# A change to a kernel

A Trainium2 kernel in Tile. Each change is traced through the code before it is run; then its result is given, and at the end why.

## The inputs

From the reference program:

~~~python
D_MODEL = 1024
BATCH = 1
SEQ = 256
DEPTH = 2
HEAD_DIM = 64
ROPE_DIM = HEAD_DIM // 4
ROPE_THETA = 500000.0
NORM_EPS = 1e-6
ATTN_SCALE = HEAD_DIM ** -0.5
NEG_INF = -1e30
FORCE_SCORE = 1e4
Q_CHUNK = 128
A_HEADS = 6
A_WIDTH = A_HEADS * HEAD_DIM
A_PATTERNS = ((128, 1), (512, 4), (2048, 16))
A_BLOCK = 128
B_HEADS = 4
B_WIDTH = B_HEADS * HEAD_DIM
CMP_BLOCK = 32
CMP_STRIDE = 16
CMP_HIDDEN = 128
SEL_BLOCK = 64
SEL_TOP = 16
WIN_SIZE = 512
WIN_BLOCK = 128
C_HEADS = 4
C_WIDTH = C_HEADS * HEAD_DIM
MOBA_BLOCK = 256
MOBA_TOP = 3
MOBA_Q_CHUNK = 64
IN_SIZES = (A_WIDTH, A_WIDTH, A_WIDTH, A_WIDTH,
            B_WIDTH, HEAD_DIM, HEAD_DIM, HEAD_DIM, HEAD_DIM, HEAD_DIM, HEAD_DIM, 3 * B_HEADS, B_WIDTH,
            C_WIDTH, C_WIDTH, C_WIDTH, C_WIDTH,
            D_MODEL, D_MODEL, D_MODEL)
IN_WIDTH = sum(IN_SIZES)
kernel_name = 'hybrid_dilated_nsa_moba_block'
_drawn_inputs = setup_inputs
def setup_inputs(seed: int = 0) -> dict:
    key = jax.random.key(seed)
    ks = jax.random.split(key, 20)
    def nrm(k, shape, fan_in):
        return jax.random.normal(k, shape, jnp.float32) * fan_in ** -0.5
    def gain(k, shape):
        return 1.0 + 0.05 * jax.random.normal(k, shape, jnp.float32)
    return {
        'x': jax.random.normal(ks[0], (BATCH, SEQ, D_MODEL), jnp.float32),
        'positions': jnp.broadcast_to(jnp.arange(SEQ, dtype=jnp.int32)[None, :], (BATCH, SEQ)),
        'norm_g': gain(ks[1], (DEPTH, D_MODEL)),
        'w_in': nrm(ks[2], (DEPTH, D_MODEL, IN_WIDTH), D_MODEL),
        'q_norm_a': gain(ks[3], (DEPTH, HEAD_DIM)),
        'k_norm_a': gain(ks[4], (DEPTH, HEAD_DIM)),
        'q_norm_b': gain(ks[5], (DEPTH, HEAD_DIM)),
        'k_norm_b': gain(ks[6], (DEPTH, HEAD_DIM)),
        'q_norm_c': gain(ks[7], (DEPTH, HEAD_DIM)),
        'k_norm_c': gain(ks[8], (DEPTH, HEAD_DIM)),
        'cmp_pos': 0.1 * jax.random.normal(ks[9], (DEPTH, CMP_BLOCK, HEAD_DIM), jnp.float32),
        'cmp_k_w1': nrm(ks[10], (DEPTH, CMP_BLOCK * HEAD_DIM, CMP_HIDDEN), CMP_BLOCK * HEAD_DIM),
        'cmp_k_w2': nrm(ks[11], (DEPTH, CMP_HIDDEN, HEAD_DIM), CMP_HIDDEN),
        'cmp_v_w1': nrm(ks[12], (DEPTH, CMP_BLOCK * HEAD_DIM, CMP_HIDDEN), CMP_BLOCK * HEAD_DIM),
        'cmp_v_w2': nrm(ks[13], (DEPTH, CMP_HIDDEN, HEAD_DIM), CMP_HIDDEN),
        'w_br_a': nrm(ks[14], (DEPTH, A_WIDTH, D_MODEL), A_WIDTH),
        'w_br_b': nrm(ks[15], (DEPTH, B_WIDTH, D_MODEL), B_WIDTH),
        'w_br_c': nrm(ks[16], (DEPTH, C_WIDTH, D_MODEL), C_WIDTH),
        'w_out': nrm(ks[17], (DEPTH, D_MODEL, D_MODEL), D_MODEL),
    }
def setup_inputs(seed=0):
    import zlib
    import numpy as np
    out = dict(_drawn_inputs(seed))
    spreads = {}
    factors = {'norm_g': 3.184,
     'q_norm_a': 8.0,
     'k_norm_a': 8.0,
     'q_norm_b': 8.0,
     'k_norm_b': 8.0,
     'q_norm_c': 8.0,
     'k_norm_c': 8.0,
     'cmp_pos': 4.378}
    for name, (base, spread) in spreads.items():
        noise = np.random.default_rng([zlib.crc32(name.encode()), seed]).standard_normal(out[name].shape)
        drawn = base * np.exp(spread * noise) if base else spread * noise
        out[name] = jnp.asarray(drawn.astype(out[name].dtype))
    for name, factor in factors.items():
        out[name] = (out[name] * factor).astype(out[name].dtype)
    return out
~~~

## The kernel

This version passes the check below. Parts that the changes do not touch are left out, as marked.

~~~python
import math
from contextlib import ExitStack
import numpy as np
import concourse.bass as bass
import concourse.tile as tile
from concourse import mybir
from concourse._compat import with_exitstack
F32 = mybir.dt.float32
F32R = mybir.dt.float32r
I32 = mybir.dt.int32
BF16 = mybir.dt.bfloat16
AF = mybir.ActivationFunctionType
ALU = mybir.AluOpType
AX = mybir.AxisListType
PSUM = bass.MemoryType.PSUM
P = 128
S = 256
D = 1024
L = 2
KT = D // P
HD = 64
EPS = 1e-6
BIG = 1e30
NCMP = 15
QA, KA, VA, ZA = 0, 384, 768, 1152
QB, KCB, VCB, GB, ZB = 1536, 1792, 1856, 2176, 2188
QC, KC, VC, ZC = 2444, 2700, 2956, 3212
GATE = 3468
C_ID, C_MC, C_MA, C_MX, C_RV, C_END = 0, 128, 512, 896, 928, 930
F_FR, F_PI, F_GN, F_PO, F_END = 0, 16, 96, 104, 106
# ... lines 31 to 45 left out
def freq_array():
    f = np.float32(500000.0) ** (-np.arange(8, dtype=np.float32) / np.float32(8))
    c = np.zeros((P, F_GN), np.float32)
    c[:, :F_PI] = np.tile(f, 2)[None]
    c[:, F_PI:] = np.repeat(np.array(inv_two_pi_parts(), np.float32), 16)[None]
    return c
WO = ((0, 3), (3, 6), (6, 8))
FIRST = [("b0", 0, 0), ("b0", 0, 1)]
def weight_blocks():
    out = []
    for l in range(L):
        def cols(key, *rs):
            for h in range(2):
                out.append(((key, l, h), [('w_in', l, 4 * h, 4 * h + 4, rs)]))
        cols("b0", (QB, QB + 320))
        cols("b1", (VCB + 64, VCB + 128), (VCB + 192, VCB + 256), (VCB + 128, VCB + 192),
             (VCB + 256, VCB + 320), (VCB, VCB + 64), (GB, GB + 12))
        cols("zb", (ZB, ZB + 256))
        for i in range(3):
            cols(f"a{i}", (QA + 384 * i, QA + 384 * i + 384))
        for i in range(2):
            cols(f"c{i}", (QC + 384 * i, QC + 384 * i + 384))
        cols("za", (ZA, ZA + 384))
        cols("zc", (ZC, ZC + 256))
        def gate(key, c0):
            for i, (k0, k1) in enumerate(WO):
                out.append(((key, l, i), [('w_in', l, k0, k1, ((c0, c0 + 512),))]))
        def branch(b, i):
            out.append((("br" + b, l, i), [('w_br_' + b, l, 0, 3 if b == "a" else 2, ((512 * i, 512 * i + 512),))]))
        for z, b in ((1, "b"), (0, "a")):
            for i in range(2):
# ... lines 77 to 82 left out
        for h in range(2):
            for i, (k0, k1) in enumerate(WO):
                out.append((("wo", l, h, i), [('w_out', l, k0, k1, ((512 * h, 512 * h + 512),))]))
    return out
def block_shape(b):
    return sum(p[3] - p[2] for p in b[1]), sum(r[1] - r[0] for r in b[1][0][4])
NPART = 5
def inv_two_pi_parts():
    from fractions import Fraction
    x = Fraction(10 ** 69, 6283185307179586476925286766559005768394338798750211641949889184615632)
    out = []
    for _ in range(NPART):
        q = Fraction(2) ** (math.floor(math.log2(float(x))) - 11)
        v = (x // q) * q
        out.append(float(v))
        x -= v
    return out
@with_exitstack
def hybrid_kernel(ctx, tc, x, fst, norm_g, rowsin, gbin, cw1, cw2, wst, cst, frq, out):
    nc = tc.nc
    V, A, G, T = nc.vector, nc.scalar, nc.gpsimd, nc.tensor
    cp = ctx.enter_context(tc.tile_pool(name="cp", bufs=1))
    wp = ctx.enter_context(tc.tile_pool(name="wp", bufs=1))
    sp = ctx.enter_context(tc.tile_pool(name="sp", bufs=2))
    ps_mm = ctx.enter_context(tc.tile_pool(name="ps_mm", bufs=3, space=PSUM))
    ps_s = ctx.enter_context(tc.tile_pool(name="ps_s", bufs=2, space=PSUM))
    ps_t = ctx.enter_context(tc.tile_pool(name="ps_t", bufs=2, space=PSUM))
    ps_o = ctx.enter_context(tc.tile_pool(name="ps_o", bufs=1, space=PSUM))
    def mmps(name):
        return ps_mm.tile([P, 512], F32, tag="mm", name=name)
    def sps(name):
        return ps_s.tile([P, 512], F32, tag="s", name=name)
    def ops(name):
        return ps_o.tile([P, 512], F32, tag="o", name=name)
    def tps(name):
        return ps_t.tile([P, 512], F32, tag="t", name=name)
    ctx.enter_context(tc.manual_schedule(engines={mybir.EngineType.PE}))
    junk_w = sp.tile([P, 512], F32, tag="f2", bufs=3, name="junk_w")
    V.memset(junk_w[:, 0:P], 1.0)
    halfneg = cp.tile([P, 16], F32, name="halfneg")
    V.memset(halfneg, -0.5)
    warm = cp.tile([P, 1], F32, name="warm")
    A.activation(warm, halfneg[:, 0:1], AF.Sin)
    xr = cp.tile([P, 2, D], F32, name="xr")
    cs = cp.tile([P, C_END], F32, name="cs")
    rows = sp.tile([44, P], F32, tag="pe", bufs=6, name="rows")
    gbc = cp.tile([P, 6, L, 16], F32, name="gbc")
    xv = x.rearrange("b (t p) d -> p (b t) d", p=P)
    fq = cp.tile([P, F_END], F32, name="fq")
    nc.scalar.dma_start(out=fq, in_=frq)
    gn, posi = fq[:, F_GN:F_GN + KT], fq[:, F_PO:F_PO + 2].bitcast(I32)
    first = [sp.tile([P, 4, S + 320], F32, tag=tg, bufs=1, name=f"first{h}") for h, tg in enumerate(("yh", "gt"))]
    GQ = {"a": 0, "b": 1, "c": 2}
    GK = {"a": 3, "b": 4, "c": 5}
    ngb = {}
    def load_ngb(l):
        ngb[l] = sp.tile([P, D], F32, tag="big4", bufs=1, name=f"ngb{l}")
        nc.sync.dma_start(out=ngb[l], in_=norm_g[l].partition_broadcast(P))
    ident = cs[:, C_ID:C_ID + P]
    def behind(d, other):
        tc.add_manual_dep(d.ins, other.ins.name, mybir.DependencyInfo(
            mybir.DependencyClass.NoSync, mybir.DependencyReason.DATA), reason="order of issue")
    AFTER = {"b1": 0, "zb": 1}
    CHUNKS = {FIRST[0]: (1, 1, 2), FIRST[1]: (2, 2)}
    HALVES = ("b0", "b1", "zb", "a0", "a1", "a2", "c0", "c1")
    xdone, xturn, xmid, xadd = {}, {}, {}, {}
    class Stream:
        def __init__(self, ahead):
            self.items, self.done, self.out, self.ahead = weight_blocks(), 0, {}, ahead
            self.dma = self.follow = None
            self.pre = []
            self.pos = {b[0]: i for i, b in enumerate(self.items)}
            self.off, o = [], 0
            for b in self.items:
                kt, n = block_shape(b)
                self.off.append(o)
                o += 0 if b[0] in FIRST else P * kt * n
        def emit(self, i):
            key = self.items[i][0]
# ... lines 162 to 164 left out
            hi = wp.tile([P, 1536], F32R, tag="hi", bufs=5, name="hi_" + nm)
            lo = wp.tile([P, 1536], F32R, tag="lo", bufs=5, name="lo_" + nm)
            hv, lv = [z[:, :m].rearrange("p (k n) -> p k n", k=kt) for z in (hi, lo)]
            self.out[key] = hv, lv
            if key in FIRST:
                st, at = first[key[2]], 0
                for c in CHUNKS[key]:
                    sl, k0 = slice(at, at + c), 4 * key[2] + at
                    self.dma = nc.sync.dma_start(out=st[:, sl], in_=fst[:, k0:k0 + c])
                    for k in range(k0, k0 + c):
                        take_xt(k)
                    self.split(key, hv[:, sl], lv[:, sl], st[:, sl, S:])
                    at += c
                return
            raw = wp.tile([P, 1536], F32, tag="raw", bufs=3, name="raw_" + nm)
            src = wst[o:o + P * m].rearrange("(p m) -> p m", p=P)
            self.dma = nc.sync.dma_start(out=raw[:, :m], in_=src)
            if self.follow is not None:
                behind(self.dma, self.follow)
                self.follow = None
            cuts = (0, kt // 2, kt) if key[0] in HALVES else (0, kt)
            for c0, c1 in zip(cuts, cuts[1:]):
                sl = slice(c0 * n, c1 * n)
                self.split(key, hi[:, sl], lo[:, sl], raw[:, sl])
        def split(self, key, hi, lo, raw):
            a = A.activation(hi, raw, AF.Copy)
            v = V.tensor_tensor(lo, raw, hi.bitcast(F32), ALU.subtract)
            if self.pre:
                behind(v, self.pre.pop(0))
            if key[0] in AFTER and key[1]:
                ready = xdone[key[1], AFTER[key[0]]]
                if key[0] == "b1":
                    ready = xmid[key[1]] if key[2] else (ready[0], xadd[key[1]])
                for d, other in zip((a, v), ready):
                    behind(d, other)
        def get(self, key):
            self.upto(self.pos[key] + 1 + self.ahead)
            return self.out[key]
        def upto(self, want):
            while self.done < min(want, len(self.items)):
                self.emit(self.done)
                self.done += 1
    ws = Stream(2)
    tb = cp.tile([P, 2, 16], F32, name="tb")
    ts = cp.tile([P, 2, 16], F32, name="ts")
    ctab = cp.tile([P, 6, L, 2, 16], F32, name="ctab")
    stab = cp.tile([P, 6, L, 2, 16], F32, name="stab")
    def rope_head():
        n = NPART * 16
        pr, rd = [sp.tile([P, 512], F32, tag="xn", bufs=3, name="rp_" + z) for z in ("pr", "rd")]
        ang, al, tu, r2, posf = [rd[:, o:o + w] for o, w in ((160, 16), (176, 16), (192, 32), (224, 32), (256, 2))]
# ... lines 216 to 230 left out
        def minus_fraction(x, y):
            V.tensor_scalar(y, x, magic, None, ALU.add)
            V.tensor_scalar(y, y, magic, None, ALU.subtract)
            return V.tensor_tensor(x, y, x, ALU.subtract)
# ... lines 235 to 247 left out
    def rope_products():
        gl = gbc.rearrange("p i l d -> p (i l) d")
        cv = ctab.rearrange("p i l t d -> p (i l) t d")
        sv = stab.rearrange("p i l t d -> p (i l) t d")
        n = 6 * L
        def mul(dst, tab, g, w):
            last = V.tensor_tensor(dst, tab.unsqueeze(1).broadcast_to([P, n, 2, w]),
                                     g.unsqueeze(2).broadcast_to([P, n, 2, w]), ALU.mult)
            return last
        mul(cv, tb, gl, 16)
        mul(sv[:, :, :, 0:8], ts[:, :, 0:8], gl[:, :, 8:16], 8)
        ws.pre.append(mul(sv[:, :, :, 8:16], ts[:, :, 8:16], gl[:, :, 0:8], 8))
    gcol = cp.tile([P, 44], F32, name="gcol")
    def gain_columns():
        for r in range(2):
            G.memset(rows[0:12, r * HD:r * HD + 16], 1.0)
        pt = tps("pt_rows")
        T.transpose(pt[:, :44], rows, ident[:44, :44])
        V.tensor_scalar(gcol[:, 0:6], pt[:, 0:6], -0.125, None, ALU.mult)
        V.tensor_copy(gcol[:, 6:44], pt[:, 6:44])
    def gvec(i, l):
        return gcol[:, 2 * i + l:2 * i + l + 1]
    def rstd(ms, n):
        G.tensor_tensor(ms, ms, halfneg[:, :n], ALU.pow)
    xhl = cp.tile([P, KT, 2, S], F32R, name="xhl")
    xh, xl = xhl[:, :, 0], xhl[:, :, 1]
    xstat = {}
    ones = cp.tile([P, P], F32, name="ones")
    V.memset(ones, 1.0)
    r0 = cp.tile([P, 3, 2], F32, name="r0")
    rB = cp.tile([P, S], F32, name="rB")
    pads = [cp.tile([P, 56], F32, name="pad0")]
    dg = sp.tile([P, D], F32, tag="big4", bufs=1, name="dg")
    def take_xt(k):
        xT = first[k // 4][:, k % 4, 0:S]
        A.activation(xh[:, k], xT, AF.Copy, scale=gn[:, k:k + 1])
        v = V.scalar_tensor_tensor(xl[:, k], xT, gn[:, k:k + 1], xh[:, k].bitcast(F32), ALU.mult, ALU.subtract)
        if k == 0:
            behind(v, rope[-1])
    def token_scales():
        ms = sp.tile([P, 2], F32, tag="nx_ss", name="ms0")
        for t in range(2):
            A.activation(dg, xr[:, t], AF.Square, scale=1.0 / 32, accum_out=ms[:, t:t + 1])
        V.tensor_scalar(r0[:, 0], ms, EPS, None, ALU.add)
        G.tensor_tensor(r0[:, 0], r0[:, 0], halfneg[:, :2], ALU.pow)
        V.tensor_scalar(r0[:, 1], r0[:, 0], 0.125, None, ALU.mult)
        V.tensor_scalar(r0[:, 2], r0[:, 0], 0.5, None, ALU.mult)
    def token_row():
        for t in range(2):
            A.activation(dg[:, t * P:(t + 1) * P], ident, AF.Copy, scale=r0[:, 0, t:t + 1])
        pt = tps("pt_rB")
        T.matmul(pt[:, :S], ones, dg[:, :S], start=True, stop=True)
        A.activation(rB, pt[:, :S], AF.Copy)
    def square_x(l, t, h):
        if (l, t) not in xstat:
            xstat[l, t] = sp.tile([P, 2], F32, tag="nx_ss", name=f"nss{l}_{t}")
        junk = sp.tile([P, 512], F32, tag="xn", bufs=3, name=f"junk{l}_{t}_{h}")
        xmid[l] = A.activation(junk, xr[:, t, h * 512:(h + 1) * 512], AF.Square, scale=1.0 / 32, accum_out=xstat[l, t][:, h:h + 1]), None
    xns = {}
    def norm_x(l, t):
        nm = f"{l}_{t}"
        ss = xstat[l, t]
        r = sp.tile([P, 1], F32, tag="nx_r", name="nr" + nm)
        V.scalar_tensor_tensor(r, ss[:, 0:1], EPS, ss[:, 1:2], ALU.add, ALU.add)
        rstd(r, 1)
        for h in range(2):
            xns[t, h] = xn = sp.tile([P, 512], F32, tag="xn", bufs=3, name=f"xn{nm}_{h}")
            sl = slice(h * 512, (h + 1) * 512)
            xmid[l] = xmid[l][0], V.scalar_tensor_tensor(xn, xr[:, t, sl], r, ngb[l][:, sl], ALU.mult, ALU.mult)
    def turn_x(l, t):
        for h in range(2):
            pt = tps(f"ptx{l}_{t}_{h}")
            for j in range(4):
                T.transpose(pt[:, j * P:(j + 1) * P], xns[t, h][:, j * P:(j + 1) * P], ident)
            pv = pt.rearrange("p (k n) -> p k n", k=4)
            dh = xh[:, 4 * h:4 * h + 4, t * P:(t + 1) * P]
            xdone[l, t] = (
                A.activation(dh, pv, AF.Copy),
                V.tensor_tensor(xl[:, 4 * h:4 * h + 4, t * P:(t + 1) * P], pv, dh.bitcast(F32), ALU.subtract))
    def proj_tok(l, key, n, t):
        pt = mmps(f"pj_{key}_{l}_{t}")
        for h in range(2):
            wh, wl = ws.get((key, l, h))
            for j in range(4):
                k = 4 * h + j
                a, b = xh[:, k, t * P:(t + 1) * P], xl[:, k, t * P:(t + 1) * P]
                T.matmul(pt[:, :n], a, wh[:, j], start=(k == 0), stop=False)
                T.matmul(pt[:, :n], a, wl[:, j], start=False, stop=False)
                T.matmul(pt[:, :n], b, wh[:, j], start=False, stop=(k == KT - 1))
            if h == 0:
                ag.step()
        return pt
    def proj_both(l, key, n):
        pts = [sps(f"pj_{key}_{l}_{t}") if (key, t) == ("b1", 1) else mmps(f"pj_{key}_{l}_{t}") for t in range(2)]
        def part(k, z, stop=False):
            w = ws.get((key, l, k // 4))[z]
            for t, pt in enumerate(pts):
                for y in (xh,) if z else (xh, xl):
                    T.matmul(pt[:, :n], y[:, k, t * P:(t + 1) * P], w[:, k % 4], start=(k == 0 and y is xh and not z),
                             stop=stop)
        for k in range(KT):
            part(k, 0)
            if k:
                part(k - 1, 1)
        part(KT - 1, 1, True)
        return pts
    def proj_feat(l, key, f0, nf, nm):
        w = [ws.get((key, l, h)) for h in range(2)]
        pts = []
        for f in range(nf):
            fs = slice((f0 + f) * P, (f0 + f + 1) * P)
            pt = ((sps, tps)[f] if (l, key) == (0, "zb") else mmps)(nm + f"_{f}")
            for k in range(KT):
                wh, wl = w[k // 4]
                T.matmul(pt, wh[:, k % 4, fs], xhl[:, k].rearrange("p i s -> p (i s)"), start=(k == 0), stop=False)
                T.matmul(pt[:, 0:S], wl[:, k % 4, fs], xh[:, k], start=False, stop=(k == KT - 1))
            if f == 0:
                ag.step()
            pts.append(pt)
        return pts
    def norm_rope(l, t, ps, segs, nm):
        n = sum(s[1] for s in segs)
        sq = sp.tile([P, 6, HD + 1], F32, tag="xn", bufs=3, name="sq" + nm)[:, :n]
        V.memset(sq[:, :, HD:], EPS)
        A.activation(sq[:, :, 0:HD], ps.rearrange("p (h d) -> p h d", d=HD), AF.Square,
                     scale=0.125 if l else r0[:, 1, t:t + 1])
        r = sp.tile([P, 6], F32, tag="qr", name="qr" + nm)
        V.tensor_reduce(r[:, :n], sq, AX.X, ALU.add)
        rstd(r[:, :n], n)
        qn = sp.tile([P, 6, HD], F32, tag="qn", bufs=4, name="qn" + nm)
        pv, rv = ps.rearrange("p (h d) -> p h d", d=HD), r[:, :n].unsqueeze(2).broadcast_to([P, n, HD])
        if l:
            V.tensor_tensor(qn[:, :n], pv, rv, ALU.mult)
        else:
            V.scalar_tensor_tensor(qn[:, :n], pv, r0[:, 0, t:t + 1], rv, ALU.mult, ALU.mult)
        E = G
        ra = sp.tile([P, 6, 16], F32, tag="ra", bufs=1, name="ra" + nm)
        rb = sp.tile([P, 6, 16], F32, tag="rb", name="rb" + nm)
        for h0, hn, gi in segs:
            hs = slice(h0, h0 + hn)
            E.tensor_tensor(ra[:, hs], qn[:, hs, 0:16],
                            ctab[:, gi, l, t].unsqueeze(1).broadcast_to([P, hn, 16]), ALU.mult)
            for o in (0, 8):
                E.tensor_tensor(rb[:, hs, o:o + 8], qn[:, hs, 8 - o:16 - o],
                                stab[:, gi, l, t, o:o + 8].unsqueeze(1).broadcast_to([P, hn, 8]), ALU.mult)
        E.tensor_tensor(qn[:, :n, 0:16], ra[:, :n], rb[:, :n], ALU.add)
        return qn
    def plain(l, t):
        return 1.0 if l else r0[:, 0, t:t + 1]
    def half(l, t):
        return 0.5 if l else r0[:, 2, t:t + 1]
    SLS = (slice(0, 128), slice(128, 384))
    class Unit:
        def __init__(self, nm, qT, kT, vv, mask, po, prow, gate=None, first=True, last=True, pre=0, extra=None):
            self.__dict__.update(locals())
        def score(self, t):
            if t == 0:
                self.st = sps("s_" + self.nm)
            c1 = self.pre + 128
            o, n = (0, c1) if t == 0 else (c1, self.pre + 256)
            T.matmul(self.st[:, o:o + n], self.qT[:, t * P:(t + 1) * P], self.kT[:, 0:n], start=True, stop=True)
        def soft(self):
            st, nm, c1 = self.st, self.nm, self.pre + 128
            m = sp.tile([P, 2], F32, tag="m", bufs=6, name="m_" + nm)
            den = sp.tile([P, 2], F32, tag="den", bufs=6, name="den_" + nm)
            pe = sp.tile([P, 384], F32, tag="pe", bufs=6, name="pe_" + nm)
# ... lines 414 to 421 left out
            r = sp.tile([P, 2], F32, tag="r", bufs=6, name="r_" + nm)
# ... lines 423 to 428 left out
        def turn(self):
            pt = tps("pt_" + self.nm)
            for i in range(3):
                T.transpose(pt[:, i * P:(i + 1) * P], self.pe[:, i * P:(i + 1) * P], ident)
            self.pT = self.pe
            A.activation(self.pT, pt[:, :384], AF.Copy)
        def value(self, kt):
            o = self.po()[self.prow:self.prow + 64]
            if kt == 0:
                T.matmul(o[:, 0:256], self.vv(0), self.pT[:, 0:256], start=self.first, stop=False)
            else:
                T.matmul(o[:, 128:256], self.vv(1), self.pT[:, 256:384], start=False, stop=self.last)
    def pair(units):
        def scores():
            for t in range(2):
                for u in units:
                    u.score(t)
            for u in units:
                u.soft()
        def values():
            for kt in range(2):
                for u in units:
                    u.value(kt)
        return [scores] + [u.turn for u in units] + [values]
    class Agenda:
        def __init__(self):
            self.at, self.half, self.due = 0, 0, {}
        def add(self, later, f, rank=0):
            self.due.setdefault(self.at + later, []).append((rank, f))
        def step(self):
            at = self.at if self.half else self.at - 0.5
            for _, f in sorted(self.due.pop(at, []), key=lambda z: z[0]):
                f()
            self.at += self.half
            self.half = 1 - self.half
        def end(self):
            if not self.half:
                self.step()
            self.step()
    ag = Agenda()
    mC, mA = cs[:, C_MC:C_MC + 384], cs[:, C_MA:C_MA + 384]
    cw = {}
    def load_compress(l):
        w1t = sp.tile([P, 2, 16, P], F32, tag="gt", bufs=1, name=f"w1l{l}")
        w2t = sp.tile([HD, 2, 3, HD], F32, tag="w2", bufs=1, name=f"w2l{l}")
        for i in range(2):
            behind(nc.sync.dma_start(out=w1t[:, i], in_=cw1[l, :, i]), ws.dma)
        behind(nc.sync.dma_start(out=w2t, in_=cw2[l]), ws.dma)
        cw[l] = w1t, w2t
    for l in range(L):
        LN = f"l{l}"
        qTb = sp.tile([P, 2, S], F32, tag="qTb", bufs=1, name="qTb" + LN)
        kTb = sp.tile([P, 2, 16 + S], F32, tag="kTb", bufs=1, name="kTb" + LN)
        G.memset(kTb[:, 0, NCMP:16], 0.0)
        kc2 = sp.tile([P, 2, P], F32, tag="kc2", bufs=1, name="kc2" + LN)
        vb = sp.tile([P, 2, 2, HD], F32, tag="vb", bufs=1, name="vb" + LN)
        gs = sp.tile([P, 2, 3, 4], F32, tag="gs", bufs=1, name="gs" + LN)
        vct = sp.tile([NCMP, HD], F32, tag="vct", bufs=1, name="vct" + LN)
        silz = sp.tile([P, 7, S], F32, tag="silz", bufs=1, name="silz" + LN)
        if l == 0:
            pads.append(sp.tile([P, 8], F32, tag="pad1", bufs=1, name="pad1"))
        ogt = [sp.tile([P, 2, n, S], F32R, tag=tg, bufs=1, name=f"og{n}{tg}{LN}")
               for n, tg in ((3, "oga"), (2, "ogb"))]
        where = [(0, 0), (0, 1), (0, 2), (1, 0), (1, 1), (2, 0), (2, 1)]
        def b0(t, pj=None):
            pj = proj_tok(l, "b0", 320, t) if pj is None else pj
            qn = norm_rope(l, t, pj[:, :320], ((0, 4, GQ["b"]), (4, 1, GK["b"])), f"b0{LN}{t}")
            G.tensor_copy(qn[:, 5], qn[:, 4])
            def post():
                pt = tps(f"ptqb{LN}{t}")
                for h in (4, 0, 2):
                    T.transpose(pt[:, h * HD:h * HD + P], qn[:, h:h + 2], ident)
                pv = pt[:, 256:384].rearrange("p (m r) -> p m r", r=2)
                for r in range(2):
                    rs = slice(r * HD, (r + 1) * HD)
                    V.tensor_scalar(kc2[rs, 0, t * HD:(t + 1) * HD], pv[rs, :, r], gvec(GK["b"], l)[rs], None, ALU.mult)
                V.tensor_scalar(qTb[:, :, t * P:(t + 1) * P], pt[:, 0:256].rearrange("p (h n) -> p h n", h=2),
                                gvec(GQ["b"], l), None, ALU.mult)
            return post
        def b1(t, pj=None):
            pj = proj_tok(l, "b1", 332, t) if pj is None else pj
            qn = norm_rope(l, t, pj[:, :128], ((0, 2, GK["b"]),), f"b1{LN}{t}")
            G.tensor_copy(qn[:, 2:6].rearrange("p (i r) d -> p i r d", r=2),
                          qn[:, 0:2].unsqueeze(2).broadcast_to([P, 2, 2, HD]))
            A.activation(vb[:, t].rearrange("p i d -> p (i d)"), pj[:, 128:256], AF.Copy, scale=plain(l, t))
            vcd = sp.tile([P, 2, HD], F32, tag="vcd", bufs=2, name=f"vcd{LN}{t}")
            for i in range(2):
                A.activation(vcd[:, i], pj[:, 256:320], AF.Copy, scale=plain(l, t))
            A.activation(gs[:, t].rearrange("p k h -> p (k h)"), pj[:, 320:332], AF.Tanh, scale=half(l, t))
            def post():
                pt = tps(f"ptkb{LN}{t}")
                T.transpose(pt[:, 256:384], vcd.rearrange("p h d -> p (h d)"), ident)
                for i in range(2):
                    T.transpose(pt[:, i * P:(i + 1) * P], qn[:, 2 + 2 * i:4 + 2 * i], ident)
                pv = pt[:, 256:384].rearrange("p (m r) -> p m r", r=2)
                for r in range(2):
                    rs = slice(r * HD, (r + 1) * HD)
                    V.tensor_copy(kc2[rs, 1, t * HD:(t + 1) * HD], pv[rs, :, r])
                V.tensor_scalar(kTb[:, :, 16 + t * P:16 + (t + 1) * P], pt[:, 0:256].rearrange("p (h n) -> p h n", h=2),
                                gvec(GK["b"], l), None, ALU.mult)
                if t == 1:
                    V.tensor_scalar(gs, gs, 1.0, None, ALU.add)
                    V.tensor_scalar(gs[:, :, 1:3], gs[:, :, 1:3], 0.5, None, ALU.mult)
            return post
        def compress():
            hold = {}
            def blocks():
                bl = sp.tile([P, 2, 16, 16], F32, tag="big4", bufs=1, name="bl" + LN)
                pc = gcol[:, 12 + 16 * l:28 + 16 * l]
                for i in range(2):
                    src = kc2[:, i].rearrange("p (c j) -> p j c", j=8)
                    for hf in range(2):
                        V.tensor_tensor(bl[:, i, 8 * hf:8 * hf + 8, 0:NCMP], src[:, :, hf:hf + NCMP],
                                        pc[:, 8 * hf:8 * hf + 8].unsqueeze(2).broadcast_to([P, 8, NCMP]), ALU.add)
                hold["bl"] = bl
                hold["ph"] = ops("ph" + LN)
                V.memset(hold["ph"][:, 0:HD], 0.0)
            def hidden():
                w1t = cw[l][0]
                bl, ph = hold["bl"], hold["ph"]
                for j in range(16):
                    for q in range(4):
                        T.matmul(ph[32 * q:32 * q + NCMP, 0:HD], bl[:, q // 2, j, 0:NCMP],
                                 w1t[:, q // 2, j, q % 2 * HD:q % 2 * HD + HD], start=(j == 0), stop=(j == 15))
                th = sp.tile([P, HD], F32, tag="cth", bufs=1, name="cth" + LN)
                A.activation(th, ph[:, 0:HD], AF.Tanh, scale=0.5)
                V.scalar_tensor_tensor(th, th, 1.0, ph[:, 0:HD], ALU.add, ALU.mult)
                hold["hh"] = th
            def turn():
                ph = ops("pht" + LN)
                T.transpose(ph[:HD, 0:P], hold["hh"], ident)
                ht = sp.tile([HD, P], F32, tag="cht", bufs=1, name="cht" + LN)
                V.tensor_scalar(ht, ph[:HD, 0:P], 0.5, None, ALU.mult)
                hold["ht"] = ht.rearrange("p (q c) -> p q c", c=32)[:, :, 0:NCMP]
            def result():
                ht, w2t = hold["ht"], cw[l][1]
                p2 = ops("p2" + LN)
                for q in range(2):
                    T.matmul(p2[:, 0:NCMP], w2t[:, q, 0:2].rearrange("p a d -> p (a d)"), ht[:, q],
                             start=(q == 0), stop=(q == 1))
                for q in range(2):
                    T.matmul(p2[:NCMP, HD:P], ht[:, 2 + q], w2t[:, q, 2], start=(q == 0), stop=(q == 1))
                V.tensor_copy(kTb[:, 0, 0:NCMP], p2[:, 0:NCMP])
                V.tensor_copy(vct, p2[:NCMP, HD:P])
            return [blocks, hidden, turn, result]
        pcT = sp.tile([NCMP, 4, S], F32, tag="big4", bufs=1, name="pcT" + LN)
        s1s = {}
        def cmp_scores(h, sc):
            pr, hp = h // 2, h % 2
            if pr not in s1s:
                s1s[pr] = sp.tile([P, 2, 2, NCMP], F32, tag="s1", bufs=2, name=f"s1{pr}{LN}")
            V.tensor_tensor(s1s[pr][:, :, hp], sc, cs[:, C_MX:C_MX + 32].rearrange("p (t c) -> p t c", t=2)[:, :, 0:NCMP],
                            ALU.add)
        def cmp_soft(pr):
            s1 = s1s[pr]
            hs = slice(2 * pr, 2 * pr + 2)
            m1 = sp.tile([P, 2, 2], F32, tag="m1", name=f"m1{pr}{LN}")
            m1b = m1.unsqueeze(3).broadcast_to([P, 2, 2, NCMP])
            V.tensor_reduce(m1, s1, AX.X, ALU.min)
            V.tensor_tensor(s1, s1, m1b, ALU.subtract)
            A.activation(s1, s1, AF.Exp, scale=-1.0)
            V.tensor_reduce(m1, s1, AX.X, ALU.add)
            V.reciprocal(m1, m1)
            V.tensor_tensor(m1, m1, gs[:, :, 0, hs], ALU.mult)
            V.tensor_tensor(m1, m1, cs[:, C_RV:C_RV + 2].unsqueeze(2).broadcast_to([P, 2, 2]), ALU.mult)
            V.tensor_tensor(s1, s1, m1b, ALU.mult)
        def cmp_turn(pr):
            s1 = s1s[pr]
            pt = tps(f"ptc{pr}{LN}")
            for hp in range(2):
                for t in range(2):
                    T.transpose(pt[:NCMP, (2 * hp + t) * P:(2 * hp + t + 1) * P], s1[:, t, hp], ident)
            A.activation(pcT[:, 2 * pr:2 * pr + 2].rearrange("p h s -> p (h s)"), pt[:NCMP], AF.Copy)
        def qk_branch(br, nh, tag, size):
            np_ = nh // 2
            al = sp.tile([P, size], F32, tag=tag, bufs=1, name=f"qkv{br}{LN}")
            n = np_ * S
            qT, kT = [al[:, i * n:(i + 1) * n].rearrange("p (a s) -> p a s", s=S) for i in range(2)]
            vt = al[:, 2 * n:3 * n].rearrange("p (t c) -> p t c", t=2)
            kinds = [("q", h) for h in range(nh)] + [("k", h) for h in range(nh)]
            first_qn = []
            def block(b, t):
                heads = kinds[6 * b:6 * b + 6]
                nv = 6 - len(heads)
                pj = proj_tok(l, f"{br}{b}", 384, t)
                ts_ = slice(t * P, (t + 1) * P)
                if nv:
                    v0 = (6 * b + len(heads) - 2 * nh) * HD
                    A.activation(vt[:, t, v0:v0 + nv * HD], pj[:, len(heads) * HD:384], AF.Copy, scale=plain(l, t))
                if not heads:
                    return None
                segs = []
                for ty, gi in (("q", GQ[br]), ("k", GK[br])):
                    ix = [i for i, z in enumerate(heads) if z[0] == ty]
                    if ix:
                        segs.append((ix[0], len(ix), gi))
                qn = norm_rope(l, t, pj[:, :len(heads) * HD], segs, f"{br}{b}{LN}{t}")
                def post_pair():
                    if t == 0:
                        return
                    pt = tps(f"ptq{br}{b}{LN}")
                    for t_, z in ((0, first_qn[0]), (1, qn)):
                        T.transpose(pt[:, t_ * P:(t_ + 1) * P], z[:, 0:2], ident)
                    ty, hh_ = heads[0]
                    A.activation((qT if ty == "q" else kT)[:, hh_ // 2], pt[:, 0:S], AF.Copy, scale=gvec(segs[0][2], l))
                if len(heads) == 2:
                    if t == 0:
                        first_qn.append(qn)
                    return post_pair
                def post():
                    pt = tps(f"ptq{br}{b}{LN}{t}")
                    for i in range(len(heads) // 2):
                        T.transpose(pt[:, i * P:(i + 1) * P], qn[:, 2 * i:2 * i + 2], ident)
                    for h0, hn, gi in segs:
                        ty, hh_ = heads[h0]
                        dst = (qT if ty == "q" else kT)[:, hh_ // 2:(hh_ + hn) // 2, ts_]
                        A.activation(dst, pt[:, h0 * HD:(h0 + hn) * HD].rearrange("p (h n) -> p h n", n=P),
                                     AF.Copy, scale=gvec(gi, l))
                return post
            return (qT, kT, vt), [(lambda b=b, t=t: block(b, t)) for b in range(3 * nh // 6) for t in range(2)]
        def z_feat(key, f, nf, i):
            pts = proj_feat(l, key, f, nf, f"pz{key}{f}{LN}")
            pz = sp.tile([P, 2 * S], F32, tag="f2", bufs=3, name=f"zs{key}{f}{LN}")[:, :nf * S]
            for j, pt in enumerate(pts):
                zj = pz[:, j * S:(j + 1) * S]
                A.activation(zj, pt[:, S:2 * S], AF.Copy)
                V.tensor_tensor(zj, pt[:, 0:S], zj, ALU.add)
            if l == 0:
                G.tensor_tensor(pz.rearrange("p (f s) -> p f s", s=S), pz.rearrange("p (f s) -> p f s", s=S),
                                rB.unsqueeze(1).broadcast_to([P, nf, S]), ALU.mult)
            tz = sp.tile([P, 2 * S], F32, tag="f2", bufs=3, name=f"tz{key}{f}{LN}")
            A.activation(tz[:, :nf * S], pz, AF.Tanh, scale=0.5)
            V.scalar_tensor_tensor(silz[:, i:i + nf].rearrange("p f s -> p (f s)"), tz[:, :nf * S], 1.0, pz,
                                   ALU.add, ALU.mult)
        def gate_tok(key, dst):
            pg = {}
            def part(i):
                wh, wl = ws.get((key, l, i))
                for t in range(2):
                    if i == 0:
                        pg[t] = mmps(f"pg{key}{t}{LN}")
                    for k in range(*WO[i]):
                        a, b = xh[:, k, t * P:(t + 1) * P], xl[:, k, t * P:(t + 1) * P]
                        w = k - WO[i][0]
                        T.matmul(pg[t], a, wh[:, w], start=(k == 0), stop=False)
                        T.matmul(pg[t], a, wl[:, w], start=False, stop=False)
                        T.matmul(pg[t], b, wh[:, w], start=False, stop=(k == KT - 1))
                    if i == 2:
                        A.activation(dst()[:, t], pg[t], AF.Tanh, scale=half(l, t))
                    if t == 0:
                        ag.step()
            return [lambda i=i: part(i) for i in range(3)]
        def finish(po, i):
            og = sp.tile([P, 2 * S], F32, tag="f2", bufs=3, name=f"og{i}{LN}")[:, :S]
            V.tensor_tensor(og, po[:, 0:S], silz[:, i], ALU.mult)
            b, k = where[i]
            A.activation(ogt[b][:, 0, k], og, AF.Copy)
            V.tensor_tensor(ogt[b][:, 1, k], og, ogt[b][:, 0, k].bitcast(F32), ALU.subtract)
        def pair_out(nm):
            hold = []
            def get():
                if not hold:
                    hold.append(ops(nm))
                return hold[0]
            return get
        def attn_b():
            out_ = []
            both = pair_out(f"pob{LN}")
            for i in (1, 0):
                for pr in range(2):
                    po = lambda pr=pr: both()[:, pr * S:(pr + 1) * S]
                    pre = 0 if i else 16
                    st = pair([Unit(f"b{h}{i}{LN}", qTb[h % 2 * HD:h % 2 * HD + HD, pr],
                                    kTb[h % 2 * HD:h % 2 * HD + HD, i, 16 - pre:], lambda kt, i=i: vb[:, kt, i], mC,
                                    po, h % 2 * HD, gate=gs[:, :, 1 + i, h], first=(i == 1 and pr == 0), last=False,
                                    pre=pre, extra=None if i else (lambda sc, h=h: cmp_scores(h, sc)))
                               for h in (2 * pr, 2 * pr + 1)])
                    if i == 0:
                        def s0(f=st[0], pr=pr):
                            f()
                            cmp_soft(pr)
                        def s2(f=st[-1], po=po, pr=pr):
                            f()
                            for hq in range(2):
                                T.matmul(po()[hq * HD:hq * HD + HD, 0:S], vct, pcT[:, 2 * pr + hq],
                                         start=False, stop=(pr == 1))
                            if pr:
                                for q in range(2):
                                    finish(both()[:, q * S:(q + 1) * S], 3 + q)
                        st = [s0] + st[1:3] + [lambda pr=pr: cmp_turn(pr), s2]
                    out_.append(st)
            return out_
        def attn(br, qkv, nh, mask, f0):
            qT, kT, vt = qkv
            out_ = []
            for pr in range(nh // 2):
                po = pair_out(f"po{br}{pr}{LN}")
                st = pair([Unit(f"{br}{h}{LN}", qT[h % 2 * HD:h % 2 * HD + HD, pr], kT[h % 2 * HD:h % 2 * HD + HD, pr],
                                lambda kt, h=h: vt[:, kt, h * HD:(h + 1) * HD], mask, po, h % 2 * HD)
                           for h in (2 * pr, 2 * pr + 1)])
                def end(f=st[-1], po=po, pr=pr):
                    f()
                    finish(po(), f0 + pr)
                out_.append(st[:-1] + [end])
            return out_
        ag.__init__()
        def piece(fill, due=None):
            post = fill()
            if post is not None:
                ag.add(due - ag.at, post)
            ag.end()
        def task(start, st, lags):
            later = start - ag.at
            ag.add(later, st[0], 3)
            for lag, f in zip(lags, st[1:]):
                ag.add(later + lag, f, 2 if f is st[-1] else 1)
        def zb():
            z_feat("zb", 0, 2, 3)
        if l == 0:
            junk = tps("junk")
            for _ in range(9):
                T.matmul(junk[:, 0:P], junk_w[:, 0:P], junk_w[:, 0:P], start=True, stop=True)
            ws.ahead = 0
            rope = rope_head()
            pjs0 = proj_both(0, "b0", 320)
            rope_tables(*rope[:-1])
            ws.upto(4)
            for o, i in ((xr, xv), (cs, cst), (gbc.rearrange("p a b c -> p (a b c)"), gbin.partition_broadcast(P)),
                         (rows, rowsin)):
                d = nc.sync.dma_start(out=o, in_=i)
                behind(d, ws.follow or ws.dma)
                ws.follow = d
            rope_products()
            token_scales()
            ws.ahead = 2
            posts0 = [b0(t, pjs0[t]) for t in range(2)]
            pjs = proj_both(0, "b1", 332)
            gain_columns()
            ag.add(4, lambda: [f() for f in posts0])
            ag.end()
            token_row()
            posts1 = [b1(t, pjs[t]) for t in range(2)]
            ag.add(4.5, lambda: [f() for f in posts1])
            ag.end()
            piece(zb)
        else:
            piece(lambda: b0(0), 4.5)
            ws.ahead = 0
            piece(lambda: b1(0), 5.5)
            ws.ahead = 2
            turn_x(l, 1)
            piece(lambda: b0(1), 4.5)
            piece(lambda: b1(1), 5.5)
            piece(zb)
        qkv_a, blocks_a = qk_branch("a", 6, "yh", 2304)
        qkv_c, blocks_c = qk_branch("c", 4, "yl", 2048)
        begin = 7
        tb_ = attn_b()
        for n_, f in zip((-1, 0, 2, 3), compress()):
            ag.add(begin + n_ - ag.at, f)
        for n_, st in zip((0, 2, 4, 6), tb_):
            task(begin + n_, st, (3, 4, 4, 6) if len(st) == 5 else (3, 3, 5))
        begin += 9
        for n_, st in enumerate(attn("a", qkv_a, 6, mA, 0) + attn("c", qkv_c, 4, mC, 5)):
            task(begin + 2 * n_, st, (2, 2, 4))
        for i, f in enumerate(blocks_a + blocks_c):
            piece(f, (9, 9, 11, 11, None, None, 19, 19, 16, 16)[i])
            if (l, i) == (0, 0):
                load_compress(0)
        for f in (lambda: z_feat("za", 0, 2, 0), lambda: z_feat("za", 2, 1, 2), lambda: z_feat("zc", 0, 2, 5)):
            piece(f)
        gt = sp.tile([P, 8, 512], F32, tag="gt", bufs=1, name="gt" + LN)
        ogt.append(sp.tile([P, 2, 2, S], F32R, tag="qTb", bufs=1, name=f"ogc{LN}"))
        def turn_y(yt, j, t):
            def go():
                pt = tps(f"pty{j}{t}{LN}")
                for i in range(4):
                    T.transpose(pt[:, i * P:(i + 1) * P], yt[:, i * P:(i + 1) * P], ident)
                pv = pt.rearrange("p (k n) -> p k n", k=4)
                y2 = yh[:, 4 * j:4 * j + 4, t * P:(t + 1) * P]
                A.activation(y2, pv, AF.Copy, scale=0.25)
                V.scalar_tensor_tensor(yl[:, 4 * j:4 * j + 4, t * P:(t + 1) * P], pv, 0.25, y2.bitcast(F32),
                                       ALU.mult, ALU.subtract)
            return go
        def gate(b, j):
            for part in gate_tok(f"g{b}{j}", lambda: gt[:, 4 + 2 * j:6 + 2 * j]):
                piece(part)
        def branch(b, j, t):
            bi, nk = {"a": (0, 3), "b": (1, 2), "c": (2, 2)}[b]
            wh, wl = ws.get(("br" + b, l, j))
            pu = mmps(f"pu{b}{j}{t}{LN}")
            for k in range(nk):
                gh, gl = [ogt[bi][:, z, k, t * P:(t + 1) * P] for z in range(2)]
                T.matmul(pu, gh, wh[:, k], start=(k == 0), stop=False)
                T.matmul(pu, gh, wl[:, k], start=False, stop=False)
                T.matmul(pu, gl, wh[:, k], start=False, stop=(k == nk - 1))
            y = gt[:, 2 * j + t]
            if b == "b":
                V.scalar_tensor_tensor(y, gt[:, 4 + 2 * j + t], 1.0, pu, ALU.add, ALU.mult)
                return
            ut = sp.tile([P, 512], F32, tag="f2", bufs=3, name=f"ut{b}{j}{t}{LN}")
            V.scalar_tensor_tensor(ut, gt[:, 4 + 2 * j + t], 1.0, pu, ALU.add, ALU.mult)
            V.tensor_tensor(y, y, ut, ALU.add)
        for b in "ba":
            for j in range(2):
                gate(b, j)
            for j in range(2):
                for t in range(2):
                    branch(b, j, t)
        yh = yl = None
        turns = []
        for j in range(2):
            gate("c", j)
            if yh is None:
                assert not ag.due, sorted(ag.due)
                yh = sp.tile([P, KT, S], F32R, tag="yh", bufs=1, name="yh" + LN)
                yl = sp.tile([P, KT, S], F32R, tag="yl", bufs=1, name="yl" + LN)
            for t in range(2):
                branch("c", j, t)
                turns.append(turn_y(gt[:, 2 * j + t], j, t))
            if j == 0:
                ag.add(0, turns.pop(0))
                ag.add(0, turns.pop(0))
        def out_part(pw, h, t, k0, k1):
            ts_ = slice(t * P, (t + 1) * P)
            for k in range(k0, k1):
                i = 0 if k < 3 else 1 if k < 6 else 2
                wh, wl = ws.get(("wo", l, h, i))
                w = k - WO[i][0]
                T.matmul(pw, yh[:, k, ts_], wh[:, w], start=(k == 0), stop=False)
                T.matmul(pw, yh[:, k, ts_], wl[:, w], start=False, stop=False)
                T.matmul(pw, yl[:, k, ts_], wh[:, w], start=False, stop=(k == KT - 1))
# ... lines 861 to 890 left out
def kernel(**inputs):
# ... lines 892 to 894 left out
    gains = np.stack([a[k] for k in ('q_norm_a', 'q_norm_b', 'q_norm_c', 'k_norm_a', 'k_norm_b', 'k_norm_c')])
    def block(pieces):
        blk = []
        for name, l, k0, k1, ranges in pieces:
            w = a[name][l].reshape(-1, P, a[name].shape[2])[k0:k1]
            blk.append(np.concatenate([w[:, :, c0:c1] for c0, c1 in ranges], axis=2))
        return np.concatenate(blk).transpose(1, 0, 2)
# ... lines 902 to 920 left out
    for name, v in ins.items():
        v = np.ascontiguousarray(v)
        arrays[f"in_{name}"] = v
        args.append(nc.dram_tensor(f"in_{name}", v.shape, mybir.dt.from_np(v.dtype), kind="ExternalInput").ap())
    args.append(nc.dram_tensor("out_0", (1, S, D), F32, kind="ExternalOutput").ap())
# ... lines 926 to 930 left out
~~~

## The check

Each version is built for the chip and then run in the instruction-level simulator with its race detector on. The run must end, and the outputs must be finite and agree with the reference within bounds. A version can fail by a data race, a semaphore race, a deadlock, NaN or inf, wrong values, a read of memory that it has not written, or a refusal by the build. The simulator fills memory that was never written with NaN and refuses most reads of bytes that still belong to an earlier tile. Tile gives a tile its slot at its first write; tiles of one tag take their slots in the order in which the code first writes them, while other ready work may be reordered; a deadlock over slots is found when the kernel is built. The race detector takes semaphore waits and drains, with what follows from them, as order. Queue order serves between TensorE's matmuls and transposes, except in the row-tile case below; on another engine it does not order a compute instruction's write after an earlier compute instruction's read, whatever the distance. It also counts as data races, when nothing orders them, two engines on one PSUM bank and 32-partition quadrant, reads included; two matmuls from different row tiles of one tiling mode into one bank and quadrant; and two Pool instructions in which different Q7 cores both read or both write the same 16 partitions, the cores being counted from each operand's start partition. A wait on an engine's compute instruction covers its earlier compute instructions. Most reads of SBUF or PSUM bytes last written under another tensor's name are refused, padding included.

## Change 1, to the kernel above

~~~diff
--- before.py
+++ after.py
@@ -61,10 +61,10 @@
         cols("b1", (VCB + 64, VCB + 128), (VCB + 192, VCB + 256), (VCB + 128, VCB + 192),
              (VCB + 256, VCB + 320), (VCB, VCB + 64), (GB, GB + 12))
         cols("zb", (ZB, ZB + 256))
-        for i in range(3):
-            cols(f"a{i}", (QA + 384 * i, QA + 384 * i + 384))
-        for i in range(2):
-            cols(f"c{i}", (QC + 384 * i, QC + 384 * i + 384))
+        for b, rs in enumerate((((QA, QA + 384), (VA, VA + 128)), ((KA, KA + 384), (VA + 128, VA + 256)),
+                                ((QC, QC + 384), (VA + 256, VA + 384)), ((QC + 384, QC + 768),))):
+            for i, (k0, k1) in enumerate(WO):
+                out.append(((f"x{b}", l, i), [('w_in', l, k0, k1, rs)]))
         cols("za", (ZA, ZA + 384))
         cols("zc", (ZC, ZC + 256))
         def gate(key, c0):
@@ -144,7 +144,7 @@
             mybir.DependencyClass.NoSync, mybir.DependencyReason.DATA), reason="order of issue")
     AFTER = {"b1": 0, "zb": 1}
     CHUNKS = {FIRST[0]: (1, 1, 2), FIRST[1]: (2, 2)}
-    HALVES = ("b0", "b1", "zb", "a0", "a1", "a2", "c0", "c1")
+    HALVES = ("b0", "b1", "zb", "x0", "x1", "x2", "x3")
     xdone, xturn, xmid, xadd = {}, {}, {}, {}
     class Stream:
         def __init__(self, ahead):
@@ -326,16 +326,15 @@
                 V.tensor_tensor(xl[:, 4 * h:4 * h + 4, t * P:(t + 1) * P], pv, dh.bitcast(F32), ALU.subtract))
     def proj_tok(l, key, n, t):
         pt = mmps(f"pj_{key}_{l}_{t}")
-        for h in range(2):
-            wh, wl = ws.get((key, l, h))
-            for j in range(4):
-                k = 4 * h + j
+        for i, (k0, k1) in enumerate(WO if key[0] == "x" else ((0, 4), (4, 8))):
+            wh, wl = ws.get((key, l, i))
+            for k in range(k0, k1):
                 a, b = xh[:, k, t * P:(t + 1) * P], xl[:, k, t * P:(t + 1) * P]
-                T.matmul(pt[:, :n], a, wh[:, j], start=(k == 0), stop=False)
-                T.matmul(pt[:, :n], a, wl[:, j], start=False, stop=False)
-                T.matmul(pt[:, :n], b, wh[:, j], start=False, stop=(k == KT - 1))
-            if h == 0:
-                ag.step()
+                T.matmul(pt[:, :n], a, wh[:, k - k0], start=(k == 0), stop=False)
+                T.matmul(pt[:, :n], a, wl[:, k - k0], start=False, stop=False)
+                T.matmul(pt[:, :n], b, wh[:, k - k0], start=False, stop=(k == KT - 1))
+                if k == 3:
+                    ag.step()
         return pt
     def proj_both(l, key, n):
         pts = [sps(f"pj_{key}_{l}_{t}") if (key, t) == ("b1", 1) else mmps(f"pj_{key}_{l}_{t}") for t in range(2)]
@@ -599,38 +598,35 @@
                 for t in range(2):
                     T.transpose(pt[:NCMP, (2 * hp + t) * P:(2 * hp + t + 1) * P], s1[:, t, hp], ident)
             A.activation(pcT[:, 2 * pr:2 * pr + 2].rearrange("p h s -> p (h s)"), pt[:NCMP], AF.Copy)
-        def qk_branch(br, nh, tag, size):
-            np_ = nh // 2
+        def qkv_tiles(br, nh, tag, size):
             al = sp.tile([P, size], F32, tag=tag, bufs=1, name=f"qkv{br}{LN}")
-            n = np_ * S
+            n = nh // 2 * S
             qT, kT = [al[:, i * n:(i + 1) * n].rearrange("p (a s) -> p a s", s=S) for i in range(2)]
-            vt = al[:, 2 * n:3 * n].rearrange("p (t c) -> p t c", t=2)
-            kinds = [("q", h) for h in range(nh)] + [("k", h) for h in range(nh)]
+            return qT, kT, al[:, 2 * n:3 * n].rearrange("p (t c) -> p t c", t=2)
+        XB = (("a", [("q", h) for h in range(6)], "a", 0, 2), ("a", [("k", h) for h in range(6)], "a", 2, 2),
+              ("c", [("q", h) for h in range(4)] + [("k", 0), ("k", 1)], "a", 4, 2), ("c", [("k", 2), ("k", 3)], "c", 0, 4))
+        def qk_blocks(tiles):
             first_qn = []
             def block(b, t):
-                heads = kinds[6 * b:6 * b + 6]
-                nv = 6 - len(heads)
-                pj = proj_tok(l, f"{br}{b}", 384, t)
+                br, heads, vbr, v0, nv = XB[b]
+                n = len(heads) * HD
+                pj = proj_tok(l, f"x{b}", n + nv * HD, t)
                 ts_ = slice(t * P, (t + 1) * P)
-                if nv:
-                    v0 = (6 * b + len(heads) - 2 * nh) * HD
-                    A.activation(vt[:, t, v0:v0 + nv * HD], pj[:, len(heads) * HD:384], AF.Copy, scale=plain(l, t))
-                if not heads:
-                    return None
+                qT, kT, _ = tiles[br]
+                A.activation(tiles[vbr][2][:, t, v0 * HD:(v0 + nv) * HD], pj[:, n:n + nv * HD], AF.Copy, scale=plain(l, t))
                 segs = []
                 for ty, gi in (("q", GQ[br]), ("k", GK[br])):
                     ix = [i for i, z in enumerate(heads) if z[0] == ty]
                     if ix:
                         segs.append((ix[0], len(ix), gi))
-                qn = norm_rope(l, t, pj[:, :len(heads) * HD], segs, f"{br}{b}{LN}{t}")
+                qn = norm_rope(l, t, pj[:, :n], segs, f"x{b}{LN}{t}")
                 def post_pair():
                     if t == 0:
                         return
                     pt = tps(f"ptq{br}{b}{LN}")
                     for t_, z in ((0, first_qn[0]), (1, qn)):
                         T.transpose(pt[:, t_ * P:(t_ + 1) * P], z[:, 0:2], ident)
-                    ty, hh_ = heads[0]
-                    A.activation((qT if ty == "q" else kT)[:, hh_ // 2], pt[:, 0:S], AF.Copy, scale=gvec(segs[0][2], l))
+                    A.activation(kT[:, heads[0][1] // 2], pt[:, 0:S], AF.Copy, scale=gvec(segs[0][2], l))
                 if len(heads) == 2:
                     if t == 0:
                         first_qn.append(qn)
@@ -645,7 +641,7 @@
                         A.activation(dst, pt[:, h0 * HD:(h0 + hn) * HD].rearrange("p (h n) -> p h n", n=P),
                                      AF.Copy, scale=gvec(gi, l))
                 return post
-            return (qT, kT, vt), [(lambda b=b, t=t: block(b, t)) for b in range(3 * nh // 6) for t in range(2)]
+            return [(lambda b=b, t=t: block(b, t)) for b in range(4) for t in range(2)]
         def z_feat(key, f, nf, i):
             pts = proj_feat(l, key, f, nf, f"pz{key}{f}{LN}")
             pz = sp.tile([P, 2 * S], F32, tag="f2", bufs=3, name=f"zs{key}{f}{LN}")[:, :nf * S]
@@ -764,11 +760,11 @@
             posts0 = [b0(t, pjs0[t]) for t in range(2)]
             pjs = proj_both(0, "b1", 332)
             gain_columns()
-            ag.add(4, lambda: [f() for f in posts0])
+            ag.add(3.5, lambda: [f() for f in posts0])
             ag.end()
             token_row()
             posts1 = [b1(t, pjs[t]) for t in range(2)]
-            ag.add(4.5, lambda: [f() for f in posts1])
+            ag.add(3.5, lambda: [f() for f in posts1])
             ag.end()
             piece(zb)
         else:
@@ -780,9 +776,9 @@
             piece(lambda: b0(1), 4.5)
             piece(lambda: b1(1), 5.5)
             piece(zb)
-        qkv_a, blocks_a = qk_branch("a", 6, "yh", 2304)
-        qkv_c, blocks_c = qk_branch("c", 4, "yl", 2048)
-        begin = 7
+        qkv_a = qkv_tiles("a", 6, "yh", 2304)
+        qkv_c = qkv_tiles("c", 4, "yl", 2048)
+        begin = 7 if l else 6
         tb_ = attn_b()
         for n_, f in zip((-1, 0, 2, 3), compress()):
             ag.add(begin + n_ - ag.at, f)
@@ -791,8 +787,8 @@
         begin += 9
         for n_, st in enumerate(attn("a", qkv_a, 6, mA, 0) + attn("c", qkv_c, 4, mC, 5)):
             task(begin + 2 * n_, st, (2, 2, 4))
-        for i, f in enumerate(blocks_a + blocks_c):
-            piece(f, (9, 9, 11, 11, None, None, 19, 19, 16, 16)[i])
+        for i, f in enumerate(qk_blocks({"a": qkv_a, "c": qkv_c})):
+            piece(f, ((9, 9, 11, 11, 13, 13, 16, 16) if l else (6, 6, 8, 8, 10, 10, 12, 12))[i])
             if (l, i) == (0, 0):
                 load_compress(0)
         for f in (lambda: z_feat("za", 0, 2, 0), lambda: z_feat("za", 2, 1, 2), lambda: z_feat("zc", 0, 2, 5)):
~~~

### Trace

**1. Hunks in order.**
- `weight_blocks`: blocks a0–a2 and c0–c1 (two halves each) become x0–x3, three pieces each by `WO`; touches `wst` layout and tags hi, lo, raw.
- `HALVES`: names x0–x3; alters the split cuts.
- `proj_tok`: loops over `WO` for x keys; `ag.step()` now fires at `k == 3`.
- `qkv_tiles`, `XB`, `qk_blocks`: V heads travel with q/k blocks; tags yh, yl, qn, mm.
- Block list: 8 pieces instead of 10.
- Layer 0 posts at agenda keys 3.5 and 4.5 instead of 4 and 5.5.
- `begin` is 6 in layer 0, 7 in layer 1.
- New due lists for the block posts.

**2. Do the columns match the heads?** With QA=0, KA=384, VA=768, QC=2444:
- x0 is 384 q columns plus V 0–127, and `XB[0]` says a, v0=0, nv=2.
- x1 is KA plus V 128–255, v0=2.
- x2 is QC..QC+384, that is 256 q columns and 128 k columns (k heads 0, 1), plus V 256–383 of a, v0=4.
- x3 is QC+384..QC+768: 128 k columns (heads 2, 3) and 256 of VC, nv=4.

Widths are 512, 512, 512, 384. `n + nv * HD` gives 384+128=512 and 128+256=384. Each product fits one 2 KiB PSUM bank, the Trainium skill's limit for one matmul output (PSUM). The layout agrees.

**3. Do pieces fit hi/lo/raw, and is `wh[:, k - k0]` in range?** The largest piece is 3·512=1536, exactly the tile width. `cuts` for kt=3 are (0,1,3), for kt=2 (0,1,2), covering every row. `k - k0` runs 0..2, 0..2, 0..1. For b0 and b1, `key[0]` is "b", so the bounds are (0,4),(4,8) as before. `start` at k=0 and `stop` at k=7 bracket one group. No index leaves its tile. No tag grows in size.

**4. Can five hi/lo slots deadlock with three pieces reused by t=1?** With `ahead` 2, x0 t=0 at i=2 emits through x1_1, so x0_0, x0_1, x0_2, x1_0, x1_1 are live: five. x1_1 takes zb_1's slot, last read in the zb piece. At t=1 the same keys emit nothing new. x1 t=0, i=0 emits x1_2, which needs x0_0 free, whose last matmul was in x0 t=1, earlier on the PE. Then x2_0 takes x0_1's and x2_1 takes x0_2's. At the end, x3 i=1 emits za_0 and i=2 emits za_1, and x3's three plus those two are five again. Never is a sixth needed before a release.

**5. Agenda, layer 0.** A key d runs at the end of piece d; d−0.5 in the middle of it. b0 is piece 0, b1 is 1, zb is 2, the blocks 3..10, za/za/zc 11..13. `ag.add(3.5, ...)` at at=0 gives 3.5, mid of piece 4; at at=1 gives 4.5, mid of piece 5. Both are popped, because `proj_tok` steps once at k=3. compress `blocks` is at 5, after both posts have written kc2. hidden is 6, turn 8, result 9.

The b tasks start at 6, 8, 10, 12, with values at 11, 13, 16, 18. Task 2 reads compressed keys at 10, after result at 9. The first score, at 6, follows qTb and kTb from 3.5 and 4.5.

**6. Do post dues precede their reads and never lie in the past?** Blocks finish at 3,4,5,6,7,8,9,10; dues are 6,6,8,8,10,10,12,12. All lie ahead. begin becomes 15, so the a scores come at 15, 17, 19 and c at 21, 23, after every q/k post. V is written by x0..x3 at 3..10, and its first read is values at 19. Layer 1: blocks at 5..12, dues 9,9,11,11,13,13,16,16; scores from 16. The c posts at 16 precede c scores at 22. Ends: 27 at layer 0, with at=29 at `assert not ag.due`; 28 against 31 in layer 1. The assertion holds.

**7. The qn ring of four: does a write wait on a post that waits on it?** Layer 0 order: b0(0), b0(1), b1(0), b1(1), then x0 t0. The fifth reuses b0(0), read by the post at 3.5, later in code than the write in piece 3. PE keeps code order, so the question is whether anything on PE before mid piece 4 needs x0 t0's qn. That is x0 t1's matmuls into an mm slot; the mm order is b0_0, b0_1, b1_0, x0_0, x0_1, so x0_1 takes b0_1's bank, whose readers finished without waiting on posts. Therefore the transposes run and the slot frees. x1 t0 (piece 5) takes b1(0)'s, free at mid 5. x2 t0 (piece 7) takes x0 t0's, post at 6. x3 t0 (9) takes x1 t0's, post at 8.

Layer 1: x2 t0 in piece 9 takes x0 t0's slot, whose post is at the end of piece 9. PE between has only x2 t0's own matmuls, into a bank not held by it. x3 t0 in piece 11 likewise against the post at 11; the stalled pj holds one of three mm banks and the next piece's is another. The ring turns.

**8. PSUM "o" (one slot), "s", "t".** Order on "o", layer 0: ph 5, pht 8, p2 9, pob 11–18, a 19, 21, 23, c 25, 27. Every earlier tile is read by code before the next is first written; 18 precedes 19. On "s" each task takes two, consumed by `soft` at once (its body is partly left out); earlier holders b1_1 and zb_0 are read at pieces 1 and 2. "t" holds mostly short copies. pe with six buffers: task 3 at 12 reuses task 0's pair, freed at 11; a1 at 17 reuses task 2's, freed at 16.

**9. Is anything read before its producer, or another tile's bytes?** vt now makes the first write of the yh tile, in x0. In layer 0 the earlier tile is `first[0]`, read by `take_xt` and `split` long before. In layer 1 it is layer 0's yh, read by `out_part`; the loop driving it is left out, but layer 1's input needs its result, and x0 is piece 5. The next yh comes after the assertion, when all attention is done. For yl the same holds. gt: w1t is loaded at the end of piece 3 and read by hidden at 6; gate writes gt first at 16. The hidden wait on its DMA sits behind x1_1's load, whose raw and hi slots do not need hidden, so no cycle forms.

**10. Consumers of finished heads.** `branch("b")` runs after six gate pieces, at=20; finish b is at 18. `branch("a")` at 26, last finish 23. `branch("c")` at 29, last finish 27. Layer 1: 22 against 19, 28 against 24, 31 against 28. silz rows 0–2, 5, 6 are written at 11..13, read from 19.

**11. post bodies.** x2: q segment (0,4) writes `qT[0:2]` from columns 0–255, k segment (4,2) writes `kT[0:1]` from 256–383. x3's `post_pair` writes `kT[:, 1]` from both t, since heads[0] is k2. All four c heads are covered, with gains from GQ/GK of c. The pj bank is read by ScalarE and VectorE, which Tile orders by bank.

**12. Weighing.** No fault came out of the places traced. The riskiest access is x0 t0's qn write ahead of its slot's post; it is closed by `ag.add(3.5, ...)` landing mid x0 t1 on a PE stream that depends on nothing later. The left-out lines of `emit` and `kernel` appear to work from `weight_blocks` generically, but that rests on unseen text. The forecast is that the version passes.

Verdict before the run: it passes the check (chance of passing: 88 in 100).

### Result

The version passed the check. It also gave the right result on a Trainium2 chip.

## Why change 1 passed

A near version read memory that it had not written, or went out of bounds:

~~~text
RuntimeError: Attempt to read data for sbuf tensor kc2l0_107 (id: 28) accessed memory that's uninitialized
~~~

From that version to this one:

~~~diff
--- before.py
+++ after.py
@@ -761,9 +761,9 @@
             pjs = proj_both(0, "b1", 332)
             gain_columns()
-            ag.add(4, lambda: [f() for f in posts0])
+            ag.add(3.5, lambda: [f() for f in posts0])
             ag.end()
             token_row()
             posts1 = [b1(t, pjs[t]) for t in range(2)]
-            ag.add(4.5, lambda: [f() for f in posts1])
+            ag.add(3.5, lambda: [f() for f in posts1])
             ag.end()
             piece(zb)
~~~

The place where it could most easily have broken is `compress()`'s `blocks`, which reads all of `kc2`. With `begin = 7 if l else 6`, layer 0 schedules it at agenda key `begin - 1` = 5, the end of piece 5. Half `kc2[rs, 0, ...]` is written by `posts0`, half `kc2[rs, 1, ...]` by `posts1`.

An agenda key of d − 0.5 runs in the middle of piece d. `ag.add(3.5, ...)` at `at` = 0 puts `posts0` at 3.5, in piece 4. At `at` = 1 it puts `posts1` at 4.5, in the middle of piece 5, half a piece before `blocks`.

In the near version the adds were 4 and 4.5, giving keys 4 and 5.5. `posts0` still preceded key 5, but `posts1` fell in piece 6, after `blocks`. So `blocks` read `kc2[:, 1]` before anything in the code had written it; the message names `kc2l0_107` as uninitialized memory. That the unwritten half is index 1 is likely, since the message names only the tile.

The kernel before the change had `posts1` at 5.5 too, but `begin = 7` put `blocks` at 6. The deciding rule is from the code: `Agenda` fixes emission order, and a read must be emitted after its writer.

The trace in hindsight. Step 5 decided it: "compress `blocks` is at 5, after both posts have written kc2", with the posts at 3.5 and 4.5. Recounting piece numbers, agenda keys, slot rings and PSUM order finds one slip, without effect on the verdict: step 7's "PE between has only x2 t0's own matmuls" leaves out the transpose of `compress()`'s `turn`, which in layer 1 also has key 9 (`begin + 2`) and, being added earlier at the same rank, is emitted ahead of the post; it does not need that `qn`. Step 12 named the qn ring as the riskiest access, while the near version's run shows that the `kc2` order was the tight one, with half a piece to spare. The pass settles for this version the doubts over left-out lines in steps 8, 9 and 12: `soft`, the loop that drives `out_part`, `emit` and `kernel`. That pass is the simulator's; the right result on the chip is a separate observation.

To carry over. When a change moves the start of a scheduled chain earlier, recompute the key of every deferred writer feeding its first reader, and check that each falls strictly before the reader's key, half steps included.
